# A change to a kernel

A Trainium2 kernel in Tile. Each change is traced through the code before it is run; then its result is given, and at the end why.

## The inputs

From the reference program:

~~~python
D_MODEL = 1024
BATCH = 1
SEQ = 256
DEPTH = 1
MLA_HEADS = 4
QK_NOPE = 128
QK_ROPE = 64
V_HEAD = 128
Q_LORA = 256
KV_LORA = 256
QK_HEAD = QK_NOPE + QK_ROPE
MLA_WIDTH = MLA_HEADS * V_HEAD
HG_HEADS = 4
HG_DK = 128
HG_DV = 128
HG_FDIM = HG_HEADS * HG_DK
HG_WIDTH = HG_HEADS * HG_DV
CHUNK = 64
D_MIX = MLA_WIDTH + HG_WIDTH
D_FF = -(-8 * D_MODEL // (3 * 256)) * 256
PLE_DIM = 256
ROPE_THETA = 10000.0
EPS = 1e-6
Q_BLOCK = 128
IN_SIZES = (Q_LORA, KV_LORA, QK_ROPE, HG_FDIM, HG_FDIM, HG_FDIM, HG_WIDTH, HG_WIDTH)
D_IN = sum(IN_SIZES)
IN_SPLITS = tuple(int(v) for v in np.cumsum(IN_SIZES)[:-1])
HEAD_DIM = 64
MOBA_HEADS = 8
FOX_HEADS = 8
A_WIDTH = MOBA_HEADS * HEAD_DIM
B_WIDTH = FOX_HEADS * HEAD_DIM
ROPE_DIM = HEAD_DIM // 4
ROPE_THETA_2 = 500000.0
MOBA_BLOCK = 256
MOBA_TOPK = 3
MOBA_Q_CHUNK = 64
FORGET_BIAS_CENTER = 3.0
PEER_HEADS = 8
PEER_NKEYS = 128
PEER_NEXPERTS = PEER_NKEYS * PEER_NKEYS
PEER_KEY_DIM = 256
PEER_HALF = PEER_KEY_DIM // 2
def setup_inputs(seed=0):
    out = dict(first_inputs(seed))
    for name, value in second_inputs(seed + 1).items():
        if name != "x":
            out[name + "_2"] = value
    return out
def setup_inputs(seed=0):
    import zlib
    import numpy as np
    out = dict(_drawn_inputs(seed))
    spreads = {}
    factors = {'g_qa': 5.759,
     'g_kva': 4.327,
     'g_qn': 5.474,
     'g_kn': 6.151,
     'lb_param': 5.772,
     'g_ple': 3.817,
     'norm_mix_g_2': 4.812,
     'norm_ffn_g_2': 14.702,
     'norm_final_g_2': 8.003}
    for name, (base, spread) in spreads.items():
        noise = np.random.default_rng([zlib.crc32(name.encode()), seed]).standard_normal(out[name].shape)
        drawn = base * np.exp(spread * noise) if base else spread * noise
        out[name] = __import__('jax').numpy.asarray(drawn.astype(out[name].dtype))
    for name, factor in factors.items():
        out[name] = (out[name] * factor).astype(out[name].dtype)
    return out
~~~

## The kernel

This version passes the check below. Parts that the changes do not touch are left out, as marked.

~~~python
from contextlib import ExitStack
import numpy as np
import concourse.bass as bass
import concourse.tile as tile
from concourse import mybir
F32 = mybir.dt.float32
F32R = mybir.dt.float32r
BF16 = mybir.dt.bfloat16
I32 = mybir.dt.int32
U32 = mybir.dt.uint32
AF = mybir.ActivationFunctionType
OP = mybir.AluOpType
AX = mybir.AxisListType
PSUM = bass.MemoryType.PSUM
DRAM = bass.MemoryType.DRAM
T = 256
D = 1024
EPS = 1e-6
NEG = -(2.0 ** 100)
VC = {}
_o = 0
for _n, _w in (("g_mix", 8), ("g_qa", 2), ("g_kva", 2), ("g_qn", 1), ("g_kn", 1), ("lb", 16), ("g_ffn", 8),
               ("g_ple", 8), ("g_mix2", 8), ("g_ffn2", 8), ("b_forget", 1)):
    VC[_n] = (_o, _o + _w)
    _o += _w
NVEC = _o
CC = {}
_o = 0
for _n, _w in (("ident", 128), ("inv_freq", 32), ("negmask", 256), ("hmask", 128), ("cos2", 16), ("sin2", 16),
               ("sel", 8), ("iota", 128), ("starts", 16), ("dstart", 16), ("iota16", 16)):
    CC[_n] = (_o, _o + _w)
    _o += _w
NCON = _o
ROWS = {"qn": (0, 64), "kn": (64, 128), "hgo": (128, 640), "final": (640, 1664)}
CAND = ((0, 1, 16), (1, 2, 8), (2, 4, 5), (4, 8, 3), (8, 16, 1))
NCAND = sum((b - a) * w for a, b, w in CAND)
STARTS = []
_o = 0
for _a, _b, _w in CAND:
    for _i in range(_a, _b):
        STARTS.append(_o)
        _o += _w
TBLK = 16
CBLK = 8
LAST = 4
HBUF = 64
MAGIC = float(1.5 * 2 ** 23)
def body(tc, a, out, dbg=None):
    nc = tc.nc
    ctx = ExitStack()
    pool = lambda name, bufs=1, **k: ctx.enter_context(tc.tile_pool(name=name, bufs=bufs, **k))
    con = pool("con")
    res = pool("res")
    st = pool("st")
    ps = pool("ps", space=PSUM)
    dram = pool("dram", space=DRAM)
    V = nc.vector
    S = nc.scalar
    G = nc.gpsimd
    PE = nc.tensor
    def pmm():
        return ps.tile([128, 512], F32, name="mm", bufs=3)
    sides = []
    def tick(n):
        for g in list(sides):
            for _ in range(n):
                if next(g, "end") == "end":
                    sides.remove(g)
                    break
    def drain():
        while sides:
            tick(1)
    def unit(ap, shape, pool=False, parts=1, between=None):
        n = int(np.prod(shape))
        raw = st.tile([128, 1024], F32, name="wraw", bufs=4)
        hi = st.tile([128, 1024], F32R, name="whi", bufs=4)
        lo = st.tile([128, 1024], F32R, name="wlo", bufs=4)
        ap = ap.rearrange("p a b -> p (a b)")
        for i in range(parts):
            s = slice(i * n // parts, (i + 1) * n // parts)
            nc.sync.dma_start(raw[:, s], ap[:, s])
            S.activation(hi[:, s], raw[:, s], AF.Copy)
            (G if pool else V).tensor_tensor(lo[:, s], raw[:, s], hi[:, s].bitcast(F32), op=OP.subtract)
            if between is not None:
                between(i)
        v = lambda t: t[:, :n].rearrange("p (a b) -> p a b", a=shape[0])
        return v(hi), v(lo)
    def mm3(o, wh, wl, xh, xl, first, last):
        PE.matmul(o, wl, xh, start=first, stop=False)
        PE.matmul(o, wh, xl, start=False, stop=False)
        PE.matmul(o, wh, xh, start=False, stop=last)
    def prodT(name, n0, n1, kt, cols, x, emit, steps=0, pool=lambda u: False, pre=(), given=None):
        xh, xl = x
        held = []
        pre = list(pre)
        for u in range(n0, n1):
            wh, wl = given if given is not None and u == n0 else unit(a[name][u], (kt, cols), pool(u))
            for c in range(cols // 128):
                p = pmm()
                o = p[:, :T]
                s = slice(c * 128, (c + 1) * 128)
                for k in range(kt):
                    mm3(o, wh[:, k, s], wl[:, k, s], xh[:, k], xl[:, k], k == 0, k == kt - 1)
# ... lines 104 to 111 left out
    def natural(p, wh, wl, x, j, kts, first, last, x0=0):
        xh, xl = x
        s = slice(j * 128, (j + 1) * 128)
        for k in range(kts):
            PE.matmul(p, xl[:, x0 + k, s], wh[:, k], start=first and k == 0, stop=False)
            PE.matmul(p, xh[:, x0 + k, s], wl[:, k], start=False, stop=False)
            PE.matmul(p, xh[:, x0 + k, s], wh[:, k], start=False, stop=last and k == kts - 1)
    def nat512(name, u0, x, emit, steps=0, pre=(), pool=0):
        pj = [pmm(), pmm()]
        pre = list(pre)
        for q in range(4):
            wh, wl = unit(a[name][u0 + q], (2, 512), pool >> q & 1)
            for j in range(2):
                natural(pj[j], wh, wl, x, j, 2, q == 0, q == 3, x0=2 * q)
            if pre:
                pre.pop(0)()
            tick(steps)
        for j in range(2):
            emit(j, pj[j])
    def split(hi, lo, src):
        S.activation(hi, src, AF.Copy)
        V.tensor_tensor(lo, src, hi.bitcast(F32), op=OP.subtract)
    def split_scaled(hi, lo, src, g):
        S.activation(hi, src, AF.Copy, scale=g)
        V.scalar_tensor_tensor(lo, src, g, hi.bitcast(F32), op0=OP.mult, op1=OP.subtract)
    def rstd(r, v, ss, inv, eng=V):
        eng.tensor_scalar(v, ss, inv, EPS, op0=OP.mult, op1=OP.add)
        G.tensor_tensor(r, v, mhalf.to_broadcast([128, int(r.shape[1])]), op=OP.pow)
    class Norm:
        def __init__(self, g):
            self.g = g
            self.h = (res.tile([128, 8, T], F32R, name="hh", bufs=2), res.tile([128, 8, T], F32R, name="hl", bufs=2))
            self.parts = []
            self.r = None
        def add(self, n, x, sq=None):
            split_scaled(self.h[0][:, n], self.h[1][:, n], x, vc(self.g, n))
            whole = sq is not None
            if not whole:
                sq = st.tile([128, T], F32, name="sq", bufs=2)
            if whole and n < 4:
                G.tensor_tensor(sq, x, x, op=OP.mult)
            else:
                S.activation(sq, x, AF.Square)
            if n in (0, 7) or whole and n >= 4:
                self.parts.append(sq)
            else:
                t = st.tile([128, T], F32, name="sqa", bufs=2)
                G.tensor_tensor(t, self.parts[0], sq, op=OP.add)
                self.parts = [t]
        def make(self, bank):
            def sums():
                p = self.p = bank()
                for j in range(2):
                    js = slice(j * 128, (j + 1) * 128)
                    for i, sq in enumerate(self.parts):
                        PE.matmul(p[:, j * 2:j * 2 + 2], sq[:, js], ones[:, 0:2], start=i == 0, stop=i == len(self.parts) - 1)
                v = st.tile([128, 2], F32, name="nv", bufs=2)
                self.rn = res.tile([128, 2], F32, name="rnat", bufs=2)
                rstd(self.rn, v, p[:, 0:4:2], 1.0 / D)
            def spread():
                for j in range(2):
                    PE.matmul(self.p[:, T + j * 128:T + (j + 1) * 128], self.rn[:, j:j + 1].to_broadcast([128, 128]), ident,
                              start=True, stop=True)
                self.r = res.tile([128, T], F32, name="rbc", bufs=2)
                S.activation(self.r, self.p[:, T:], AF.Copy)
            return [sums, spread]
    def show(name, ap):
        if dbg is not None and name in dbg:
            nc.sync.dma_start(dbg[name], ap)
    xa = lambda: res.tile([128, 8, T], F32, name="xa")
    xb = lambda: res.tile([128, 8, T], F32, name="xb")
    k2 = lambda t: t.rearrange("p h t -> p (h t)")
    vec = con.tile([128, NVEC], F32, name="vec")
    nc.sync.dma_start(vec, a["vecs"])
    xT = xa()
    def vc(n, i=0, w=1):
        return vec[:, VC[n][0] + i:VC[n][0] + i + w]
    def cc(n):
        return cst[:, CC[n][0]:CC[n][1]]
    ones = con.tile([128, 128], F32, name="ones")
    G.memset(ones, 1.0)
    mhalf = con.tile([128, 1], F32, name="mhalf")
    G.memset(mhalf, -0.5)
    with tc.tile_pool(name="la", bufs=1) as la, tc.tile_pool(name="pa", bufs=1, space=PSUM) as pa:
        pax = lambda: pa.tile([128, 512], F32, name="ax", bufs=2)
        pay = lambda: pa.tile([128, 512], F32, name="ay", bufs=3)
        p = pay()
        for _ in range(12):
            PE.matmul(p[:, 0:128], ones, ones, start=True, stop=True)
        norm = Norm("g_mix")
        sqx = xb()
        def load_x(i):
            nc.sync.dma_start(xT[:, 2 * i:2 * i + 2], a["xT"][:, 2 * i:2 * i + 2])
            for n in (2 * i, 2 * i + 1):
                norm.add(n, xT[:, n], sqx[:, n])
        unit0 = unit(a["w_in"][0], (8, 128), parts=4, between=load_x)
        cst = con.tile([128, NCON], F32, name="cst")
        nc.sync.dma_start(cst[:, 0:128], a["consts"][:, 0:128])
        h = norm.h
        rows = la.tile([128, 640], F32, name="rows")
        posi = la.tile([128, 2], I32, name="posi")
        ident = cc("ident")
        tabs = {}
        low = la.tile([128, 8], F32, name="low")
        oml = la.tile([128, 8], F32, name="oml")
        rst = la.tile([128, 512], BF16, name="rst", bufs=1)
# ... lines 218 to 220 left out
        def late_loads():
            nc.sync.dma_start(cst[:, 128:], a["consts"][:, 128:])
            nc.sync.dma_start(posi, a["pos"])
            nc.sync.dma_start(rows, a["rows"][:, 0:640].to_broadcast([128, 640]))
        def bounds():
            lb = vc("lb", 0, 16).rearrange("p (r c) -> p r c", r=2)
            lbm = la.tile([128, 8], F32, name="lbm")
            V.tensor_tensor(lbm, lb[:, 0], lb[:, 1], op=OP.max)
            lbe = la.tile([128, 2, 8], F32, name="lbe")
            for r in range(2):
                V.tensor_tensor(lbe[:, r], lb[:, r], lbm, op=OP.subtract)
            S.activation(lbe, lbe, AF.Exp)
            lbs = la.tile([128, 8], F32, name="lbs")
# ... lines 234 to 238 left out
        def tables():
            late_loads()
            pos = la.tile([128, 2], F32, name="pos")
            V.tensor_copy(pos, posi)
            ang = la.tile([128, 2, 32], F32, name="ang")
            V.tensor_tensor(ang, cc("inv_freq")[:, None, :].to_broadcast([128, 2, 32]),
                            pos[:, :, None].to_broadcast([128, 2, 32]), op=OP.mult)
            ang = ang.rearrange("p j f -> p (j f)")
            yield
            for step in (2 * np.pi * 2 ** 11, 2 * np.pi):
                k = la.tile([128, 64], F32, name="redk", bufs=1)
                V.tensor_scalar(k, ang, float(1.0 / step), MAGIC, op0=OP.mult, op1=OP.add)
                V.tensor_scalar(k, k, MAGIC, None, op0=OP.subtract)
                kh = la.tile([128, 64], F32, name="redh", bufs=1)
                V.tensor_scalar(kh, k, 2.0 ** -10, MAGIC, op0=OP.mult, op1=OP.add)
                V.tensor_scalar(kh, kh, MAGIC, 2.0 ** 10, op0=OP.subtract, op1=OP.mult)
                kl = la.tile([128, 64], F32, name="redl", bufs=1)
                V.tensor_tensor(kl, k, kh, op=OP.subtract)
                yield
                lack = 2.4492935982947064e-16 * step / (2 * np.pi)
                for c in _pieces(step) + [lack]:
                    for kk in (kh, kl):
                        t = la.tile([128, 64], F32, name="red", bufs=2)
# ... lines 262 to 265 left out
            sinv = la.tile([128, 2, 32], F32, name="sinv")
            cosv = la.tile([128, 2, 32], F32, name="cosv")
            S.activation(sinv.rearrange("p j f -> p (j f)"), ang, AF.Sin)
            ab = la.tile([128, 64], F32, name="ab")
# ... lines 270 to 273 left out
            for n in ("qn", "kn"):
                g = rows[:, ROWS[n][0]:ROWS[n][1]]
                c = la.tile([128, 2, 2, 32], F32, name="cosg" + n)
                s = la.tile([128, 2, 2, 32], F32, name="sing" + n)
# ... lines 278 to 288 left out
        zh = la.tile([128, 2, 3, 2, T], F32, name="zh")
        cT = la.tile([128, 4, T], F32, name="c4")
        krr = la.tile([128, 2, 64], F32, name="krr")
        vi = la.tile([128, 2, 512], F32, name="vi")
        gz = la.tile([128, 2, 512], F32, name="gz")
        mixT = []
        am = [la.tile([128, 2, 128], F32, name=f"am{i}") for i in range(4)]
        qeb = [la.tile([128, 2, 4, 128], F32, name=f"qeb{d}") for d in range(2)]
# ... lines 297 to 299 left out
        def hgrn():
            sa = res.tile([128, 8, T], F32, name="hh", bufs=2)
            sb = res.tile([128, 8, T], F32, name="hl", bufs=2)
            both = lambda t: t.rearrange("p (d h) t -> p d h t", d=2)
            flat = lambda t: t.rearrange("p d h t -> p (d h t)")
            chunks = lambda t: t.rearrange("p h (c t) -> p (h c) t", t=64)
            qi, ki, ke = both(sa[:, 0:4]), both(sa[:, 4:8]), both(sb[:, 0:4])
            kEn = sb[:, 4:8].rearrange("p (d h) (j v) -> p d (h j) v", d=2, v=128)
            mid, last = (31, 32), (63, 0)
            for hp in range(2):
                while ("z", hp) not in ready:
                    yield
                A, B, C = [la.tile([128, 2, 2, T], F32, name="h" + n) for n in "ABC"]
# ... lines 313 to 324 left out
                for d in range(2):
                    w = slice(None, None, -1 if d else 1)
                    V.tensor_tensor_scan(k2(B[:, d])[:, w], rst, k2(A[:, d])[:, w], 0.0, op0=OP.mult, op1=OP.add)
                bc = [chunks(B[:, d]) for d in range(2)]
                at = lambda d, i: bc[d][:, :, i:i + 1].to_broadcast([128, 8, 64])
                yield
                for d in range(2):
                    V.tensor_tensor(chunks(C[:, d]), bc[d], at(d, mid[d]), op=OP.subtract)
                S.activation(flat(A), flat(C), AF.Exp)
                S.activation(flat(C), flat(C), AF.Exp, scale=-1.0)
# ... lines 335 to 338 left out
                for d in range(2):
                    V.tensor_tensor(chunks(A[:, d]), at(d, last[d]), bc[d], op=OP.subtract)
                S.activation(flat(A), flat(A), AF.Exp)
                S.activation(flat(C), flat(B), AF.Exp)
# ... lines 343 to 348 left out
                for d in range(2):
# ... lines 350 to 352 left out
                    dec = la.tile([128, 2, 4], F32, name=f"dec{d}", bufs=1)
# ... lines 354 to 356 left out
                for d in range(2):
                    for j in range(2):
                        p = pax()
                        ts = slice(j * 128, (j + 1) * 128)
                        for hh in range(2):
                            PE.matmul(p[:, hh * 128:(hh + 1) * 128], ki[:, d, hh, ts], qi[:, d, hh, ts], start=True, stop=True)
                            PE.transpose(p[:, (2 + hh) * 128:(3 + hh) * 128], ke[:, d, hh, ts], ident)
                        pv = p.rearrange("p (h t) -> p h t", h=4)
                        m = am[d * 2 + j]
                        hm = cc("hmask")[:, d * 64:(d + 1) * 64]
                        for s in range(2):
                            r = slice(s * 64, (s + 1) * 64)
                            V.tensor_tensor(m[r, :, r], pv[r, 0:2, r], hm[r, None, :].to_broadcast([64, 2, 64]), op=OP.mult)
                        S.activation(kEn[:, d, 2 * j:2 * j + 2], pv[:, 2:4], AF.Copy)
                        yield
                while "vi" not in ready:
                    yield
                prev = [None, None]
                for n in range(3):
                    for d in range(2):
                        c = n if d == 0 else 3 - n
                        nxt = c + 1 if d == 0 else c - 1
                        p = pax()
                        r = slice((c % 2) * 64, (c % 2) * 64 + 64)
                        for hh in range(2):
                            g = hp * 2 + hh
                            PE.matmul(p[:, hh * 128:(hh + 1) * 128], kEn[r, d, c // 2 * 2 + hh],
                                      vi[r, c // 2, g * 128:(g + 1) * 128], start=True, stop=True)
                        sn = la.tile([128, 2, 128], F32, name=f"state{d}{nxt}")
                        pv = p[:, 0:256].rearrange("p (h v) -> p h v", h=2)
                        if prev[d] is None:
                            S.activation(sn, pv, AF.Copy)
                        else:
                            for hh in range(2):
# ... lines 391 to 396 left out
        def hgrn_out():
            for hp in range(2):
                while ("s", hp) not in ready:
                    yield
                for j in range(2):
                    for hh in range(2):
                        p = pax()
                        g = hp * 2 + hh
                        vs = vi[:, j, g * 128:(g + 1) * 128]
# ... lines 406 to 417 left out
            mixT.extend([res.tile([128, 8, T], F32R, name=n, bufs=2)[:, 0:4] for n in ("hh", "hl")])
            for j in range(2):
                on = la.tile([128, 4, 128], F32, name="on", bufs=1)
                ov = zh[:, :, 0, :, j * 128:(j + 1) * 128]
                sq = la.tile([128, 4, 128], F32, name="tA", bufs=2)
                q4 = lambda t: t.rearrange("p (q h) v -> p q h v", q=2)
                S.activation(q4(sq), ov, AF.Square)
                ss = la.tile([128, 4], F32, name="onss", bufs=2)
                V.tensor_reduce(ss, sq, AX.X, OP.add)
                f = [la.tile([128, 4], F32, name=f"onf{i}", bufs=1) for i in range(2)]
# ... lines 428 to 437 left out
        ssq = la.tile([128, 2, 4], F32, name="ssq")
        ssk = la.tile([128, 2, 4], F32, name="ssk")
        rc = la.tile([128, 2, 2], F32, name="rc")
        r2 = la.tile([128, 2, 2], F32, name="r2")
        cR = xb().bitcast(F32R)
        cRh, cRl = cR[:, 0:4], cR[:, 4:8]
        vm = la.tile([128, 2, 512], F32, name="vm")
        qT = la.tile([128, 4, T], F32, name="qT")
        kT = la.tile([128, 4, T], F32, name="kT")
        qrT = la.tile([128, 2, T], F32, name="qrT")
        krT = la.tile([128, 2, T], F32, name="krT")
        h4 = lambda t: t.rearrange("p (h d) -> p h d", h=4)
        bc4 = lambda t, w: t[:, :, None].to_broadcast([128, 4, w])
        def rope_nat(dst, src, n, j, nh):
            c, s = tabs[n]
            t = la.tile([128, nh, 64], F32, name=f"rp{nh}", bufs=1)
            sw = src.rearrange("p h (b f) -> p h b f", b=2)[:, :, ::-1]
            V.tensor_tensor(t.rearrange("p h (b f) -> p h b f", b=2), sw,
                            s[:, j][:, None].to_broadcast([128, nh, 2, 32]), op=OP.mult)
            cb = c[:, j].rearrange("p b f -> p (b f)")[:, None].to_broadcast([128, nh, 64])
            V.tensor_tensor(dst, src, cb, op=OP.mult)
            V.tensor_tensor(dst, dst, t, op=OP.add)
        def heads_T(src, f, dst, g, js):
            t = la.tile([128, 4, 128], F32, name="qs", bufs=1)
            V.tensor_tensor(t, h4(src), bc4(f, 128), op=OP.mult)
            p = pay()
            for hh in range(4):
                PE.transpose(p[:, hh * 128:(hh + 1) * 128], t[:, hh], ident)
            S.activation(dst[:, :, js], h4(p), AF.Copy, scale=vc(g))
        def pairs_T(src, dst, js):
            p = pay()
            for i in range(2):
                PE.transpose(p[:, i * 128:(i + 1) * 128], src[:, 2 * i:2 * i + 2].rearrange("p h d -> p (h d)"), ident)
            V.tensor_copy(dst[:, :, js], p[:, 0:256].rearrange("p (i t) -> p i t", i=2))
        def latent_stats():
            csq = [la.tile([128, T], F32, name=f"csq{k}") for k in range(2)]
# ... lines 474 to 481 left out
            f = [la.tile([128, 4], F32, name=f"lsf{i}") for i in range(1)]
            rstd(rc.rearrange("p i j -> p (i j)"), f[0], p[:, 0:8:2], 1.0 / 256)
            V.tensor_tensor(r2, rc, rc, op=OP.mult)
        def q_chain(j, pq, pr):
            yield
            js = slice(j * 128, (j + 1) * 128)
            sq = la.tile([128, 4, 192], F32, name="tA", bufs=2)
# ... lines 489 to 492 left out
            f = [la.tile([128, 4], F32, name=f"qf{i}", bufs=1) for i in range(2)]
# ... lines 494 to 496 left out
            t = la.tile([128, 4, 64], F32, name="qrs", bufs=1)
# ... lines 498 to 500 left out
            tr = la.tile([128, 4, 64], F32, name="qrr", bufs=1)
# ... lines 502 to 504 left out
        def k_chain(j, pk):
            yield
            js = slice(j * 128, (j + 1) * 128)
            sq = la.tile([128, 4, 192], F32, name="tA", bufs=2)
            S.activation(sq[:, :, 0:128], h4(pk), AF.Square)
            V.tensor_reduce(ssk[:, j], sq[:, :, 0:128], AX.X, OP.add)
            ksq = la.tile([128, 64], F32, name="ksq", bufs=1)
            krs = la.tile([128, 1], F32, name="krs", bufs=2)
# ... lines 513 to 515 left out
            f = [la.tile([128, 4], F32, name=f"qf{i}", bufs=1) for i in range(2)]
# ... lines 517 to 521 left out
            t1 = la.tile([128, 1, 64], F32, name="krp", bufs=1)
            rope_nat(t1, krr[:, j][:, None], "kn", j, 1)
            tk = la.tile([128, 4, 64], F32, name="krs4", bufs=1)
# ... lines 525 to 527 left out
        def mla_q(pq, pr):
            for j in range(2):
                yield from q_chain(j, pq[j], pr[:, j * 256:(j + 1) * 256])
            ready.add("q")
        def mla_k(pk):
            for j in range(2):
                yield from k_chain(j, pk[j])
            yield from mla()
        def mla():
            scale = float(192 ** -0.5)
            for hp in range(2):
                PT = la.tile([128, 2, 2, T], F32, name="c4")
                for j in range(2):
                    js = slice(j * 128, (j + 1) * 128)
                    mx = la.tile([128, 2], F32, name="mx", bufs=2)
                    sm = la.tile([128, 2], F32, name="sm", bufs=2)
                    pr_ = la.tile([128, 2, T], F32, name="pr", bufs=2)
# ... lines 545 to 573 left out
        def emit_z(n, o):
            if n < 4:
                V.tensor_tensor(cT[:, n], o, nm1.r, op=OP.mult)
                split_scaled(cRh[:, n], cRl[:, n], cT[:, n], vc("g_qa" if n < 2 else "g_kva", n % 2))
                return
            i = n - 4
            t = zh[:, i // 6, i % 6 // 2, i % 2]
            if i % 6 < 4:
                V.tensor_tensor(t, o, nm1.r, op=OP.mult)
            else:
                V.scalar_tensor_tensor(t, o, 0.5, nm1.r, op0=OP.mult, op1=OP.mult)
        nm1 = norm
        steps = nm1.make(pay)
        def first_spread():
            steps[1]()
            bounds()
        def emit_vi(j, p):
            S.activation(vi[:, j], p, AF.Copy, scale=nm1.rn[:, j:j + 1])
        def emit_gz(j, p):
            zg = la.tile([128, 512], F32, name="tA", bufs=2)
            V.tensor_scalar(zg, p, nm1.rn[:, j:j + 1], 0.5, op0=OP.mult, op1=OP.mult)
            S.activation(gz[:, j], zg, AF.Tanh)
            V.scalar_tensor_tensor(gz[:, j], gz[:, j], 1.0, zg, op0=OP.add, op1=OP.mult)
            G.tensor_tensor(gz[:, j], gz[:, j], rows[:, 128:640], op=OP.mult)
# ... lines 598 to 604 left out
        for j in range(2):
            p = pmm()
            natural(p[:, :64], wh, wl, h, j, 8, True, True)
            S.activation(krr[:, j], p[:, :64], AF.Copy, scale=nm1.rn[:, j:j + 1])
        while "tabs" not in ready:
            tick(1)
        wu0, wu1 = unit(a["w_qb0"], (2, 512)), unit(a["w_qb1"], (2, 256))
        pq, pr = [pay(), pay()], pay()
        for j in range(2):
            natural(pq[j], *wu0, (cRh[:, 0:2], cRl[:, 0:2]), j, 2, True, True)
            natural(pr[:, j * 256:(j + 1) * 256], *wu1, (cRh[:, 0:2], cRl[:, 0:2]), j, 2, True, True)
        sides.append(mla_q(pq, pr))
        nat512("w_in_nat", 0, h, emit_vi, 2)
# ... lines 618 to 622 left out
        for j in range(2):
            natural(pk[j], *wu0, (cRh[:, 2:4], cRl[:, 2:4]), j, 2, True, True)
            pv = pmm()
            natural(pv, *wu1, (cRh[:, 2:4], cRl[:, 2:4]), j, 2, True, True)
            S.activation(vm[:, j], pv, AF.Copy, scale=rc[:, 1, j:j + 1])
        sides.append(mla_k(pk))
        prodT("w_in", 10, 16, 8, 128, h, emit_z, 1, pool=lambda u: u % 3 == 1)
        ready.add(("z", 1))
        nat512("w_in_nat", 4, h, emit_gz, 4, pool=4)
        ready.add("gz")
        x1 = xT
        def half(k0, x, emit):
            for n in range(8):
                wh, wl = unit(a["w_o"][n][:, k0:k0 + 4], (4, 128))
                o = pmm()[:, :T]
                for k in range(4):
                    mm3(o, wh[:, k], wl[:, k], x[0][:, k], x[1][:, k], k == 0, k == 3)
                emit(n, o)
                tick(4)
        def emit_a(n, o):
            V.tensor_tensor(x1[:, n], xT[:, n], o, op=OP.add)
        def emit_r(n, o):
            V.tensor_tensor(x1[:, n], x1[:, n], o, op=OP.add)
            norm.add(n, x1[:, n])
# ... lines 647 to 653 left out
    with tc.tile_pool(name="lf", bufs=1) as la, tc.tile_pool(name="pf", bufs=1, space=PSUM) as pf:
        pfx = lambda: pf.tile([128, 512], F32, name="fx", bufs=2)
        n1 = norm
        act = (la.tile([128, 22, T], F32R, name="acth"), la.tile([128, 22, T], F32R, name="actl"))
        hold = {}
        def emit_gu(n, o):
            f, up = n // 2, n % 2
            t = la.tile([128, T], F32, name=f"gu{up}", bufs=2)
            V.tensor_tensor(t, o, n1.r, op=OP.mult)
            if up == 0:
                s = la.tile([128, T], F32, name="gsi", bufs=2)
                S.activation(s, t, AF.Silu)
                hold[0] = s
            else:
                V.tensor_tensor(t, t, hold[0], op=OP.mult)
                split(act[0][:, f], act[1][:, f], t)
# ... lines 670 to 672 left out
        for n in range(8):
            p = pmm()
            for k0, k1 in ((0, 8), (8, 16), (16, 22)):
                wh, wl = unit(a["w_down"][n][:, k0:k1], (k1 - k0, 128))
                for k in range(k1 - k0):
                    kk = k0 + k
                    mm3(p[:, :T], wh[:, k], wl[:, k], act[0][:, kk], act[1][:, kk], kk == 0, kk == 21)
            V.tensor_tensor(x2[:, n], x1[:, n], p[:, :T], op=OP.add)
            norm2.add(n, x2[:, n])
        show("x2", x2)
        pT = la.tile([128, 2, T], F32, name="pT")
        nc.sync.dma_start(pT, a["pT"])
        pR = (la.tile([128, 2, T], F32R, name="pRh"), la.tile([128, 2, T], F32R, name="pRl"))
        split(pR[0], pR[1], pT)
        pp = la.tile([128, 8, T], F32, name="pp")
        def emit_pp(n, o):
            S.activation(pp[:, n], o, AF.Copy, scale=0.5)
        prodT("w_ple_proj", 0, 2, 2, 512, pR, emit_pp)
        x3 = xa()
        norm = Norm("g_mix2")
        def emit_ple(n, o):
            t = la.tile([128, T], F32, name="gu0", bufs=2)
            V.tensor_tensor(t, o, norm2.r, op=OP.mult)
            S.activation(t, t, AF.Tanh, scale=0.5)
            V.scalar_tensor_tensor(t, t, 1.0, pp[:, n], op0=OP.add, op1=OP.mult)
            V.tensor_tensor(x3[:, n], x2[:, n], t, op=OP.add)
            norm.add(n, x3[:, n])
        prodT("w_ple_gate", 0, 8, 8, 128, norm2.h, emit_ple, pre=norm2.make(pfx))
        show("x3", x3)
    with tc.tile_pool(name="lb", bufs=1) as la, tc.tile_pool(name="pb", bufs=1, space=PSUM) as pb:
        psc = lambda: pb.tile([128, 512], F32, name="sc", bufs=2)
        ppt = lambda: pb.tile([128, 512], F32, name="pt", bufs=2)
        pao = lambda: pb.tile([128, 512], F32, name="ao", bufs=1)
        nb = norm
        h = nb.h
        identr = la.tile([128, 128], F32R, name="identr")
        G.tensor_copy(identr, ident)
        negr = la.tile([128, 256], F32R, name="negr")
        G.tensor_copy(negr, cc("negmask"))
        selr = la.tile([128, 8, T], F32R, name="selr")
        V.tensor_copy(selr, cc("sel")[:, :, None].to_broadcast([128, 8, T]))
        cr = la.tile([128, T], F32R, name="cr")
        crn = la.tile([128, T], F32R, name="crn")
        G.memset(cr.bitcast(F32), 0.0)
        def forget():
# ... lines 718 to 721 left out
            fl = la.tile([8, T], F32, name="fl")
            V.tensor_tensor(fl, p[0:8, :T], nb.r[0:8], op=OP.mult)
            V.tensor_scalar(fl, fl, vc("b_forget")[0:8], None, op0=OP.add)
            fa = la.tile([8, T], F32, name="fa")
            V.scalar_tensor_tensor(fa, fl, -1.0, fl, op0=OP.mult, op1=OP.max)
            S.activation(fa, fa, AF.Exp, scale=-1.0)
            S.activation(fa, fa, AF.Ln, bias=ones[0:8, 0:1])
            V.scalar_tensor_tensor(fl, fl, 0.0, fa, op0=OP.min, op1=OP.subtract)
            one8 = la.tile([8, T], F32, name="one8")
            G.memset(one8, 1.0)
            cum = la.tile([8, T], F32, name="cum")
            V.tensor_tensor_scan(cum, one8, fl, 0.0, op0=OP.mult, op1=OP.add)
            V.tensor_scalar(cum, cum, 8.0, None, op0=OP.mult)
            V.tensor_copy(cr[0:8], cum)
            V.tensor_tensor(cr[32:40], cum, cr[0:8].bitcast(F32), op=OP.subtract)
            V.tensor_scalar(crn, cr.bitcast(F32), -1.0, None, op0=OP.mult)
        qk = {nm: la.tile([128, 4, T], F32, name=nm + "T") for nm in ("qa", "ka", "qb", "kb")}
        def emit_nat(nm):
            def emit(j, p):
                t = la.tile([128, 8, 64], F32, name="mq", bufs=2)
                S.activation(t.rearrange("p h d -> p (h d)"), p, AF.Copy, scale=nb.rn[:, j:j + 1])
                c2 = cc("cos2")[:, j * 8:(j + 1) * 8][:, None].to_broadcast([128, 8, 8])
                s2 = cc("sin2")[:, j * 8:(j + 1) * 8][:, None].to_broadcast([128, 8, 8])
                x1_, x2_ = t[:, :, 0:8], t[:, :, 8:16]
                m = [la.tile([128, 8, 8], F32, name=f"mr{i}", bufs=2) for i in range(4)]
# ... lines 747 to 749 left out
                V.tensor_tensor(m[3], x2_, c2, op=OP.mult)
                V.tensor_tensor(x1_, m[0], m[1], op=OP.subtract)
                V.tensor_tensor(x2_, m[2], m[3], op=OP.add)
                p = ppt()
# ... lines 754 to 757 left out
        def emit_qk(n, o):
            V.tensor_tensor(qk["qb" if n < 4 else "kb"][:, n % 4], o, nb.r, op=OP.mult)
        vv = [la.tile([128, 2, 512], F32, name=f"vv{b}") for b in range(2)]
        def emit_vv(b):
            def emit(j, p):
                S.activation(vv[b][:, j], p, AF.Copy, scale=nb.rn[:, j:j + 1])
            return emit
        oT = [(la.tile([128, 4, T], F32R, name=f"oTh{b}"), la.tile([128, 4, T], F32R, name=f"oTl{b}")) for b in range(2)]
        def attention(b):
            q_, k_ = (qk["qa"], qk["ka"]) if b == 0 else (qk["qb"], qk["kb"])
            for j in range(2):
                js = slice(j * 128, (j + 1) * 128)
                W = 128 * (j + 1)
                sm = la.tile([128, 8], F32, name="sm2", bufs=2)
                po = pao()
                def out_head(hh, PT2):
                    for k in range(j + 1):
                        PE.matmul(po[:, hh * 64:(hh + 1) * 64], PT2[:, k], vv[b][:, k, hh * 64:(hh + 1) * 64],
                                  start=k == 0, stop=k == j)
                def scores(hh):
                    rr = slice((hh % 2) * 64, (hh % 2) * 64 + 64)
                    p = psc()
                    PE.matmul(p[:, :W], q_[rr, hh // 2, js], k_[rr, hh // 2, :W], start=True, stop=False)
                    if b == 1:
                        PE.matmul(p[:, :W], cr[:, js], selr[:, hh, :W], start=False, stop=False)
                        PE.matmul(p[:, :W], selr[:, hh, js], crn[:, :W], start=False, stop=False)
                    PE.matmul(p[:, :W], identr, negr[:, 256 - W:], start=False, stop=True)
                    mx = la.tile([128, 1], F32, name="mx2", bufs=4)
                    V.tensor_reduce(mx, p[:, :W], AX.X, OP.max)
                    V.tensor_scalar(mx, mx, -0.125, None, op0=OP.mult)
                    pe = la.tile([128, T], F32, name="pe", bufs=3)
                    S.activation(pe[:, :W], p[:, :W], AF.Exp, bias=mx, scale=0.125, accum_out=sm[:, hh:hh + 1])
                    return pe
                def turn(pe):
                    p = ppt()
                    for k in range(j + 1):
                        PE.transpose(p[:, k * 128:(k + 1) * 128], pe[:, k * 128:(k + 1) * 128], ident)
                    PT2 = la.tile([128, 2, 128], F32, name="PT2", bufs=3)
                    V.tensor_copy(PT2[:, 0:j + 1], p[:, :W].rearrange("p (k t) -> p k t", t=128))
                    return PT2
# ... lines 798 to 808 left out
                o = la.tile([128, 8, 64], F32, name="ob", bufs=2)
# ... lines 810 to 816 left out
        sg = [la.tile([128, 8, T], F32, name=f"sg{b}") for b in range(2)]
        def emit_sg(n, o):
            t = la.tile([128, T], F32, name="sgt", bufs=2)
            V.tensor_tensor(t, o, nb.r, op=OP.mult)
            S.activation(sg[n // 8][:, n % 8], t, AF.Tanh, scale=0.5)
        nat512("w_in2_nat", 0, h, emit_nat("qa"), pre=[lambda: None] + nb.make(ppt))
        forget()
        nat512("w_in2_nat", 4, h, emit_nat("ka"))
# ... lines 825 to 832 left out
        mg = (res.tile([128, 8, T], F32R, name="hh", bufs=2), res.tile([128, 8, T], F32R, name="hl", bufs=2))
        for u in range(4):
            wa = unit(a["w_br"][u * 2], (4, 256))
            wb = unit(a["w_br"][u * 2 + 1], (4, 256))
            for c in range(2):
                n = u * 2 + c
                s = slice(c * 128, (c + 1) * 128)
                ts = []
                for b in range(2):
                    wh, wl = (wa, wb)[b]
# ... lines 843 to 845 left out
                    t = la.tile([128, T], F32, name=f"mt{b}", bufs=2)
                    V.scalar_tensor_tensor(t, sg[b][:, n], 1.0, p[:, :T], op0=OP.add, op1=OP.mult)
                    ts.append(t)
                V.tensor_tensor(ts[0], ts[0], ts[1], op=OP.add)
                split_scaled(mg[0][:, n], mg[1][:, n], ts[0], 0.5)
        x4 = xb()
        norm = Norm("g_ffn2")
        def emit_o2(n, o):
            V.tensor_tensor(x4[:, n], x3[:, n], o, op=OP.add)
            norm.add(n, x4[:, n])
        prodT("w_out", 0, 8, 8, 128, mg, emit_o2, pool=lambda u: u < 2)
        show("x4", x4)
    with tc.tile_pool(name="lp", bufs=1) as la, tc.tile_pool(name="pp", bufs=1, space=PSUM) as pb:
        pax = lambda: pb.tile([128, 512], F32, name="ax", bufs=5)
# ... lines 860 to 862 left out
        sv = la.tile([128, 2, 16, 16], F32, name="sv")
        si = la.tile([128, 2, 16, 16], U32, name="si")
        hs = {}
        def top16(vals, idx, src, tmp):
            V.max(vals[:, 0:8], src)
            V.max_index(idx[:, 0:8], vals[:, 0:8], src)
            V.match_replace(tmp, vals[:, 0:8], src, -3.0e38)
            V.max(vals[:, 8:16], tmp)
            V.max_index(idx[:, 8:16], vals[:, 8:16], tmp)
        def scores(n, q):
            p = pax()
            for j in range(2):
                PE.matmul(p[:, j * 128:(j + 1) * 128], q[:, j * 128:(j + 1) * 128], keys[:, n], start=True, stop=True)
            for j in range(2):
                t = la.tile([128, 128], F32, name="tk", bufs=2)
                top16(sv[:, j, n], si[:, j, n], p[:, j * 128:(j + 1) * 128], t)
        queue = []
        def emit_q(n, o):
            q = la.tile([128, T], F32, name="qh", bufs=3)
            S.activation(q, o, AF.Copy)
            queue.append((n, q))
            if len(queue) > 1:
                scores(*queue.pop(0))
        xn = (res.tile([128, 8, T], F32R, name="hh", bufs=2), res.tile([128, 8, T], F32R, name="hl", bufs=2))
        prodT("w_pq", 0, 16, 8, 128, npr.h, emit_q, 1, pool=lambda u: u % 2 == 0, pre=npr.make(pax))
        scores(*queue.pop(0))
        for n in range(8):
            t = la.tile([128, T], F32, name="xnt", bufs=2)
            G.tensor_tensor(t, x4[:, n], npr.r, op=OP.mult)
            split_scaled(xn[0][:, n], xn[1][:, n], t, vc("g_ffn2", n))
        def experts_in(c, pool=False):
            hi, lo = unit(a["expert_u"][c], (8, 128), pool)
            p = pmm()
            for k in range(8):
                mm3(p[:, :T], hi[:, k], lo[:, k], xn[0][:, k], xn[1][:, k], k == 0, k == 7)
            t = la.tile([128, T], F32, name="hs", bufs=HBUF)
            S.activation(t, p[:, :T], AF.Gelu)
            hs[c] = t
        def ahead(n):
            for _ in range(n):
                if len(hs) < HBUF:
                    experts_in(len(hs), pool=True)
        iaT = la.tile([128, T], BF16, name="iaT")
        ibT = la.tile([128, T], BF16, name="ibT")
        gT = la.tile([128, T], F32, name="gT")
        gd = dram.tile([T // TBLK, 128, 128, TBLK], F32, name="gd")
        with tc.tile_pool(name="lt", bufs=1) as lt:
            for j in range(2):
                V.tensor_scalar(sv[:, j], sv[:, j], npr.rn[:, j:j + 1], None, op0=OP.mult)
            sif = lt.tile([128, 2, 16, 16], F32, name="sif")
# ... lines 913 to 915 left out
            cand = lt.tile([128, 16, NCAND], F32, name="cand")
# ... lines 917 to 923 left out
            best = lt.tile([128, 16, 16], F32, name="best")
            pick = lt.tile([128, 16, 16], U32, name="pick")
            for q in range(16):
                t = lt.tile([128, NCAND], F32, name="tk2", bufs=2)
                top16(best[:, q], pick[:, q], cand[:, q], t)
                if q % 2 == 1:
                    ahead(1)
            gate = lt.tile([128, 16, 16], F32, name="gate")
            V.tensor_tensor(gate, best, best[:, :, 0:1].to_broadcast([128, 16, 16]), op=OP.subtract)
            S.activation(gate, gate, AF.Exp)
            gs = lt.tile([128, 16], F32, name="gs")
# ... lines 935 to 937 left out
            pf = lt.tile([128, 16, 16], F32, name="pf")
            V.tensor_copy(pf, pick)
            dv = lt.tile([128, 16, 16], F32, name="dv")
            V.tensor_copy(dv[:, :, 0:1], si2[:, :, 0, 0:1])
            V.tensor_tensor(dv[:, :, 1:16], si2[:, :, 0, 1:16], si2[:, :, 0, 0:15], op=OP.subtract)
            V.tensor_tensor(dv, dv, cc("dstart")[:, None].to_broadcast([128, 16, 16]), op=OP.add)
            ia = lt.tile([128, 16, 16], F32, name="ia")
            ib = lt.tile([128, 16, 16], F32, name="ib")
            rs = lt.tile([128, 16, 16], F32, name="rs")
            ii = lt.tile([128, 16, 16], I32, name="ii")
            i2 = lt.tile([128, 16, 16], I32, name="i2")
            sh = [128, 2, 16, 16]
            def look_up(dst, table, mult, op):
                for q in range(8):
                    qs = slice(q * 2, q * 2 + 2)
                    m = lt.tile(sh, F32, name="lk", bufs=3)
                    V.tensor_tensor(m, pf[:, qs, :, None].to_broadcast(sh), cc(table)[:, None, None].to_broadcast(sh), op=op)
                    V.tensor_tensor(m, m, mult[:, qs][:, :, None].to_broadcast(sh), op=OP.mult)
                    V.tensor_reduce(dst[:, qs], m, AX.X, OP.add)
                    ahead(1)
            look_up(ia, "starts", dv, OP.is_ge)
            V.tensor_copy(ii, ia)
            V.tensor_scalar(i2, ii, 8, None, op0=OP.arith_shift_right)
            V.tensor_scalar(ii, ii, 255, None, op0=OP.bitwise_and)
            V.tensor_copy(ia, ii)
            V.tensor_copy(rs, i2)
            V.tensor_tensor(pf, pf, rs, op=OP.subtract)
            look_up(ib, "iota16", si2[:, :, 1], OP.is_equal)
            for t, dst in ((ia, iaT), (ib, ibT), (gate, gT)):
                p = pax()
                for j in range(2):
                    PE.transpose(p[:, j * 128:(j + 1) * 128], t[:, j * 8:(j + 1) * 8].rearrange("p h k -> p (h k)"), ident)
                S.activation(dst, p[:, :T], AF.Copy)
        with tc.tile_pool(name="lg", bufs=1) as lt:
            g3 = lt.tile([128, 3, T], BF16, name="g3")
            for k in range(3):
                V.tensor_copy(g3[:, k], gT)
                if k < 2:
                    V.tensor_tensor(gT, gT, g3[:, k], op=OP.subtract)
            iota = lt.tile([128, 128, 4], BF16, name="iota4")
            V.tensor_copy(iota, cc("iota")[:, :, None].to_broadcast([128, 128, 4]))
            ahead(2)
            sq4 = [128, 128, 4]
            for tb in range(T // TBLK):
                gst = res.tile([128, 128, TBLK], F32, name="hh" if tb % 2 == 0 else "hl", bufs=2)
                for t4 in range(0, TBLK, 4):
                    p = pax()
                    ts = slice(tb * TBLK + t4, tb * TBLK + t4 + 4)
                    A = lt.tile(sq4, BF16, name="oA", bufs=2)
                    B = lt.tile(sq4, BF16, name="oB", bufs=3)
                    A3 = lt.tile([128, 3, 128, 4], BF16, name="oA3", bufs=3)
                    V.tensor_tensor(B, iota, ibT[:, None, ts].to_broadcast(sq4), op=OP.is_equal)
                    V.tensor_tensor(A, iota, iaT[:, None, ts].to_broadcast(sq4), op=OP.is_equal)
                    V.tensor_tensor(A3, A[:, None].to_broadcast([128, 3, 128, 4]), g3[:, :, None, ts].to_broadcast([128, 3, 128, 4]),
                                    op=OP.mult)
                    for i in range(4):
                        for k in range(3):
                            PE.matmul(p[:, i * 128:(i + 1) * 128], B[:, :, i], A3[:, k, :, i], start=k == 0, stop=k == 2)
                    S.activation(gst[:, :, t4:t4 + 4].rearrange("p i t -> p t i"), p.rearrange("p (t i) -> p t i", t=4), AF.Copy)
                    if t4 % 8 == 4:
                        ahead(1)
                nc.scalar.dma_start(gd[tb].rearrange("p i t -> p (i t)"), gst.rearrange("p i t -> p (i t)"))
        with tc.tile_pool(name="lv", bufs=1) as lv:
            acc = [pax() for _ in range(4)]
            ahead(HBUF)
            xr = lv.tile([128, 2, D], F32, name="xr")
            fin = lv.tile([128, D], F32, name="fin")
            nc.sync.dma_start(fin, a["rows"][:, 640:1664].to_broadcast([128, D]))
            def prepare(c, gt):
                hi, lo = unit(a["expert_v"][c:c + 1].rearrange("o p d -> p o d"), (1, 1024))
                am = lv.tile([128, T], F32, name="am", bufs=2)
                V.tensor_tensor(am.rearrange("p (b t) -> p b t", t=TBLK), hs[c].rearrange("p (b t) -> p b t", t=TBLK),
                                gt[:, :, c % CBLK], op=OP.mult)
                ah = lv.tile([128, T], F32R, name="ah", bufs=LAST)
                al = lv.tile([128, T], F32R, name="al", bufs=LAST)
                split(ah, al, am)
                return c, hi[:, 0], lo[:, 0], ah, al
            def multiply(j, n, c, hi, lo, ah, al):
                js = slice(j * 128, (j + 1) * 128)
                ns = slice(n * 512, (n + 1) * 512)
                o = acc[j * 2 + n]
                PE.matmul(o, al[:, js], hi[:, ns], start=c == 0, stop=False)
                PE.matmul(o, ah[:, js], lo[:, ns], start=False, stop=False)
                PE.matmul(o, ah[:, js], hi[:, ns], start=False, stop=c == 127)
            def final(j):
                ss = lv.tile([128, 2], F32, name="fss", bufs=2)
                for n in range(2):
                    ns = slice(n * 512, (n + 1) * 512)
                    V.tensor_tensor(xr[:, j, ns], xr[:, j, ns], acc[j * 2 + n], op=OP.add)
                    sq = lv.tile([128, 512], F32, name="fsq", bufs=1)
                    S.activation(sq, xr[:, j, ns], AF.Square, accum_out=ss[:, n:n + 1])
                f = [lv.tile([128, 1], F32, name=f"ff{i}", bufs=2) for i in range(3)]
                for n in range(2):
                    ns = slice(n * 512, (n + 1) * 512)
                    if n == 1:
                        G.tensor_tensor(f[2], ss[:, 0:1], ss[:, 1:2], op=OP.add)
                        rstd(f[0], f[1], f[2], 1.0 / D, G)
                    V.tensor_tensor(xr[:, j, ns], xr[:, j, ns], fin[:, ns], op=OP.mult)
                for n in range(2):
                    ns = slice(n * 512, (n + 1) * 512)
                    if n == 0:
                        V.tensor_scalar(xr[:, j, ns], xr[:, j, ns], f[0], None, op0=OP.mult)
                    else:
                        S.activation(xr[:, j, ns], xr[:, j, ns], AF.Copy, scale=f[0])
                    nc.sync.dma_start(out[j * 128:(j + 1) * 128, ns], xr[:, j, ns])
            gt = None
            group = []
            for c in range(128):
                if c % CBLK == 0:
                    gt = res.tile([128, T // TBLK, CBLK, TBLK], F32, name="hh" if c // CBLK % 2 == 0 else "hl", bufs=2)
                    nc.sync.dma_start(gt.rearrange("p b i t -> p b (i t)"),
                                      gd[:, :, c:c + CBLK].rearrange("b p i t -> p b (i t)"))
                if 8 <= c < 16:
                    n = c - 8
                    p = pmm()
                    for j in range(2):
                        PE.transpose(p[:, j * 128:(j + 1) * 128], x4[:, n, j * 128:(j + 1) * 128], ident)
                    S.activation(xr[:, :, n * 128:(n + 1) * 128], p[:, :T].rearrange("p (j t) -> p j t", j=2), AF.Copy)
                group.append(prepare(c, gt))
                if c < 128 - LAST or c == 127:
# ... lines 1058 to 1067 left out
def _pieces(x):
    got, rest = [], x
    for _ in range(6):
        m, e = np.frexp(rest)
        q = float(np.floor(m * 2 ** 12) * 2.0 ** (int(e) - 12))
        got.append(q)
        rest -= q
    return got
def _cols(w, c):
    k, n = w.shape
    return np.ascontiguousarray(w.reshape(k // 128, 128, n // c, c).transpose(2, 1, 0, 3))
def _kcols(w, kt, c):
    k, n = w.shape
    u = w.reshape(k // 128 // kt, kt, 128, n // c, c).transpose(3, 0, 2, 1, 4)
    return np.ascontiguousarray(u.reshape(-1, 128, kt, c))
def _consts():
    C = np.zeros((128, NCON), np.float32)
    def put(n, v):
        C[:, CC[n][0]:CC[n][1]] = v
# ... lines 1087 to 1093 left out
    an = (np.arange(256, dtype=np.float32)[:, None] * f2[None]).astype(np.float64)
# ... lines 1095 to 1098 left out
    put("sel", sel)
    put("iota", np.broadcast_to(i, (128, 128)))
    st = np.array(STARTS)
    put("starts", np.broadcast_to(st, (128, 16)))
# ... lines 1103 to 1105 left out
def layout(inputs):
    g = {k: np.asarray(v) for k, v in inputs.items()}
    A = {}
    pv = lambda v: v.reshape(-1, 128).T
    A["xT"] = g["x"][0].T.reshape(8, 128, T).transpose(1, 0, 2)
    vecs = np.zeros((128, NVEC), np.float32)
    def put(n, v):
        vecs[:v.shape[0], VC[n][0]:VC[n][1]] = v
# ... lines 1114 to 1158 left out
def kernel(**inputs):
    import concourse.bacc as bacc
    from concourse.bass_utils import run_bass_kernel_spmd
    A = layout(inputs)
    nc = bacc.Bacc("TRN2", target_bir_lowering=False, num_devices=1)
    arrays, aps = {}, {}
    for n, v in A.items():
        arrays[f"in_{n}_dram"] = v
        aps[n] = nc.dram_tensor(f"in_{n}_dram", v.shape, mybir.dt.from_np(v.dtype), kind="ExternalInput").ap()
    out = nc.dram_tensor("out_0_dram", (T, D), F32, kind="ExternalOutput").ap()
# ... lines 1169 to 1173 left out
~~~

## The check

Each version is built for the chip and then run in the instruction-level simulator with its race detector on. The run must end, and the outputs must be finite and agree with the reference within bounds. A version can fail by a data race, a semaphore race, a deadlock, NaN or inf, wrong values, a read of memory that it has not written, or a refusal by the build. The simulator fills memory that was never written with NaN and refuses most reads of bytes that still belong to an earlier tile. Tile gives a tile its slot at its first write; tiles of one tag take their slots in the order in which the code first writes them, while other ready work may be reordered; a deadlock over slots is found when the kernel is built.

## Change 1, to the kernel above

~~~diff
--- before.py
+++ after.py
@@ -41,6 +41,7 @@
         STARTS.append(_o)
         _o += _w
 TBLK = 16
+ONEH = 8
 CBLK = 8
 LAST = 4
 HBUF = 64
@@ -974,28 +975,35 @@
                 V.tensor_copy(g3[:, k], gT)
                 if k < 2:
                     V.tensor_tensor(gT, gT, g3[:, k], op=OP.subtract)
-            iota = lt.tile([128, 128, 4], BF16, name="iota4")
-            V.tensor_copy(iota, cc("iota")[:, :, None].to_broadcast([128, 128, 4]))
+            iota = lt.tile([128, 128, ONEH], BF16, name="iota4")
+            V.tensor_copy(iota, cc("iota")[:, :, None].to_broadcast([128, 128, ONEH]))
             ahead(2)
-            sq4 = [128, 128, 4]
+            sq = [128, 128, ONEH]
             for tb in range(T // TBLK):
                 gst = res.tile([128, 128, TBLK], F32, name="hh" if tb % 2 == 0 else "hl", bufs=2)
-                for t4 in range(0, TBLK, 4):
-                    p = pax()
-                    ts = slice(tb * TBLK + t4, tb * TBLK + t4 + 4)
-                    A = lt.tile(sq4, BF16, name="oA", bufs=2)
-                    B = lt.tile(sq4, BF16, name="oB", bufs=3)
-                    A3 = lt.tile([128, 3, 128, 4], BF16, name="oA3", bufs=3)
-                    V.tensor_tensor(B, iota, ibT[:, None, ts].to_broadcast(sq4), op=OP.is_equal)
-                    V.tensor_tensor(A, iota, iaT[:, None, ts].to_broadcast(sq4), op=OP.is_equal)
-                    V.tensor_tensor(A3, A[:, None].to_broadcast([128, 3, 128, 4]), g3[:, :, None, ts].to_broadcast([128, 3, 128, 4]),
-                                    op=OP.mult)
-                    for i in range(4):
-                        for k in range(3):
-                            PE.matmul(p[:, i * 128:(i + 1) * 128], B[:, :, i], A3[:, k, :, i], start=k == 0, stop=k == 2)
-                    S.activation(gst[:, :, t4:t4 + 4].rearrange("p i t -> p t i"), p.rearrange("p (t i) -> p t i", t=4), AF.Copy)
-                    if t4 % 8 == 4:
-                        ahead(1)
+                for t8 in range(0, TBLK, ONEH):
+                    ts = slice(tb * TBLK + t8, tb * TBLK + t8 + ONEH)
+                    A = lt.tile(sq, BF16, name="oA", bufs=1)
+                    B = lt.tile(sq, BF16, name="oB", bufs=2)
+                    A3 = lt.tile([128, 3, 128, ONEH], BF16, name="oA3", bufs=2)
+                    V.tensor_tensor(B, iota, ibT[:, None, ts].to_broadcast(sq), op=OP.is_equal)
+                    V.tensor_tensor(A, iota, iaT[:, None, ts].to_broadcast(sq), op=OP.is_equal)
+                    V.tensor_tensor(A3, A[:, None].to_broadcast([128, 3, 128, ONEH]),
+                                    g3[:, :, None, ts].to_broadcast([128, 3, 128, ONEH]), op=OP.mult)
+                    for t4 in range(t8, t8 + ONEH, 4):
+                        p = pax()
+                        for i in range(4):
+                            o = p[:, i * 128:(i + 1) * 128]
+                            n = t4 - t8 + i
+                            k0 = 0
+                            if i == 0:
+                                PE.matmul(o, B[:, :, n], A3[:, 0, :, n], start=True, stop=False, skip_group_check=True)
+                                k0 = 1
+                            PE.matmul(o[:, None].to_broadcast([128, 3 - k0, 128]), B[:, :, n], A3[:, k0:, :, n],
+                                      start=False, stop=True, skip_group_check=True)
+                        S.activation(gst[:, :, t4:t4 + 4].rearrange("p i t -> p t i"), p.rearrange("p (t i) -> p t i", t=4), AF.Copy)
+                        if t4 % 8 == 4:
+                            ahead(1)
                 nc.scalar.dma_start(gd[tb].rearrange("p i t -> p (i t)"), gst.rearrange("p i t -> p (i t)"))
         with tc.tile_pool(name="lv", bufs=1) as lv:
             acc = [pax() for _ in range(4)]
~~~

### Trace

1. The hunks in order.
 - A constant `ONEH = 8` is added beside `TBLK = 16`.
 - `iota` (tag `iota4`, pool `lg`) grows from [128,128,4] to [128,128,8] BF16, and its source broadcast follows.
 - `sq4` becomes `sq = [128, 128, ONEH]`.
 - The inner loop becomes an outer loop over `t8` in (0, 8) and an inner loop over `t4`. Tags `oA`, `oB`, `oA3` double in size, with bufs 2/3/3 becoming 1/2/2.
 - The twelve matmuls per bank become five: one [128,128] with `start=True`, one of two repeats, and three of three repeats, each repeated output having a zero step. `skip_group_check=True` is added.
 - The evacuation and `ahead(1)` move into the `t4` loop.

2. Names. `ONEH` is a module constant read inside `body`. `sq`, `n`, `o` and `k0` are assigned at body level. The question is whether a nested function reads one of them as a closure. `final` assigns its own `sq`; `Norm.add` takes `sq` as a parameter; `sums` binds it in its own loop. `ahead(n)` and `multiply(j, n, ...)` take `n`, and `multiply` assigns `o`. Later in the `lv` pool, `n = c - 8` is set before use. `sq4` has no printed use left after the hunk. No printed closure is altered.

3. Space in `lg`, in bytes per partition. `g3` is 3·256·2 = 1536. `iota4` is 128·8·2 = 2048. `oA` is 1·2048, `oB` is 2·2048 = 4096, `oA3` is 2·3·128·8·2 = 12288. The sum is 22016. Before it was 1536+1024+2048+3072+9216 = 16896, so growth is 5120. The question is whether this raises the peak.
 The sibling `lv`, opened after `lg` closes under the same outer pools, holds `xr` 8192, `fin` 4096, `am` 2048, `ah` 4096, `al` 4096 and `fsq` 2048, which is already 24576 bytes. Since 22016 is below 24576, and the enclosing pools are the same, the peak of the earlier version covers the new one.

4. Indices over the loops. For tb=0, t8=0: `ts` is 0:8 and t4 takes 0, 4; n is 0..3 and then 4..7. For t8=8: `ts` is 8:16, t4 is 8, 12, and n = t4-8+i again runs 0..7. For tb=15, t8=8: `ts` is 248:256, the end of T=256. `gst[:, :, t4:t4+4]` covers 0:4, 4:8, 8:12, 12:16, so all 16 columns are written before `nc.scalar.dma_start(gd[tb]...)`. Token tb·16+t4+i matches column n of `B` and `A3`. This mapping equals the old one.

5. `ahead` count. `t4 % 8 == 4` holds at 4 and 12, two calls per tb as before. The count through this loop is 8+16+2+32 = 58, below HBUF=64, and `ahead(HBUF)` tops it up. No `hs` slot is needed beyond 64.

6. Slots. Does `oA` with one buffer block? A of trip m+1 is first written by VectorE after A3 of trip m, the only reader of A of trip m, and that reader comes earlier in the code on the same engine. It closes. `oB` and `oA3` with two buffers: trip m+2 waits for the matmuls of trip m. Those need `pax` slots (five), freed by the ScalarE copies into `gst`. The `gst` slots are freed by the ScalarE-issued DMA of the previous `gst` of that tag. Every wait points backward in code order, so there is no cycle.

7. VectorE operands. `A[:, None].to_broadcast([128,3,128,8])` has free dims [0,3],[8,128],[1,8]; `g3[:, :, None, ts]` has [256,3],[0,128],[1,8]. The rank matches the old one with 8 in place of 4. All operands start at partition 0, so no two inputs start in different quadrants. Values are 0/1 in BF16, and iota up to 127 is exact.

8. Matmul operands. Stationary `B[:, :, n]` is [128,128] BF16 with element step 8. Moving `A3[:, k0:, :, n]` is 128 × 3·128 with steps [1024,3],[8,128], so 384 columns, or 256 for i=0: within 512. Both are BF16 in SBUF. The output names columns i·128..i·128+127 of one 2 KiB bank, the last being 384..511, so the bank is not left. The zero step lies in a free dim; dim 0 still steps one row.

9. Accumulation flags. The Trainium skill's PSUM page says `first_mm` clears bits for the whole bank on the quadrants written. The i=0, k=0 matmul writes 128 partitions, so all four quadrants and all 512 columns are cleared, then columns 0..127 are set. For i=0 the remaining two repeats find the bits set and add k=1 and k=2. For i=1 nothing has set columns 128..255 since the clear, so the first repeat overwrites with k=0, sets the bits, and the next two add. The same goes for i=2 and i=3. Stale contents of an earlier `pax` user are overwritten, not added.

10. Does this need a start on i=1? A start there would clear the bits of columns 0..127 only after their sums are complete, but it would also make every repeat of the same instruction overwrite. The code gives `start=False` there, and gives i=0 its start in a separate one-repeat matmul. So the flags fit the repeated output.

11. Do repeats inside one instruction see bits set by earlier repeats? The Trainium skill's TensorE page says that columns stream one per cycle and results emerge one column per cycle. The PSUM page gives the rule per destination element: "If has_written is true, accumulate". Repeat r of a column comes 128 columns after repeat r-1. Taken element by element, the second write finds the bit set. The skill does not state a measurement with a repeated matmul destination, so an evaluation of the bits once per instruction would leave only the smallest residual, a wrong value. This remains the one open risk.

12. Order of matmuls in the bank. The clear must come before i=1. The skill says matmuls start and complete in program order, and all five touch one tile and bank, so Tile keeps TensorE pairs there in queue order. The ScalarE copy reads all of `p` and waits on the matmuls by the tracked bank dependency, so the evacuation cannot collide with them.

13. Values. The sum k=0, 1, 2 is in the same order as before, over the same three BF16 parts of `gT`. If step 11 holds element by element, the result in `gd` is unchanged.

14. Weighing. Space, slots, indices, names and flags close. No printed line orders a wait forward or leaves bytes unread-before-written. The riskiest new access is the zero-step PSUM output `o[:, None].to_broadcast([128, 3 - k0, 128])`; it closes by `start=False` together with the separate `start=True` matmul at i=0 and the per-element written-bits rule. Forecast: the version passes; the leading alternative is wrong values from the repeated destination, followed by a refusal of that operand.

Verdict before the run: it passes the check (chance of passing: 68 in 100).

### Result

The version was refused by the build.

~~~text
AssertionError: Matmult output 0 (ax_9105): the access pattern [[512, 128], [0, 2], [1, 128]] ([step, count] pairs, steps in elements) names some elements more than once. No semaphore wait can go between two writes of one instruction, and bass does not define which of them stays (an accumulating DMA loses additions). Name each element once, or split the instruction into several, each waiting for the one before to complete.
  line 1178, in kernel: body(tc, aps, out)
  line 1002, in body: PE.matmul(o[:, None].to_broadcast([128, 3 - k0, 128]), B[:, :, n], A3[:, k0:, :, n],
~~~

## Trying a fix

The build refuses the output pattern [[512, 128], [0, 2], [1, 128]] of the matmul at line 1002. The 512 is the row step of a `pax` tile and 128 its partitions; step 0 with count 2 is `3 - k0` at `i == 0`, where `k0 = 1`; the last pair is the 128 columns of `o`. Each element is thus named twice. The same statement would name each three times for `i` 1 to 3. Change 1 set this off with `o[:, None].to_broadcast([128, 3 - k0, 128])`. The repair must issue the three parts as separate matmuls whose outputs name each column once, accumulating in queue order. Only this statement and its `i == 0` companion need changing; the eight-token one-hots, tags and loops can stay.

~~~diff
--- before.py
+++ after.py
@@ -996,10 +996,6 @@
                             o = p[:, i * 128:(i + 1) * 128]
                             n = t4 - t8 + i
-                            k0 = 0
-                            if i == 0:
-                                PE.matmul(o, B[:, :, n], A3[:, 0, :, n], start=True, stop=False, skip_group_check=True)
-                                k0 = 1
-                            PE.matmul(o[:, None].to_broadcast([128, 3 - k0, 128]), B[:, :, n], A3[:, k0:, :, n],
-                                      start=False, stop=True, skip_group_check=True)
+                            for k in range(3):
+                                PE.matmul(o, B[:, :, n], A3[:, k, :, n], start=k == 0, stop=k == 2)
                         S.activation(gst[:, :, t4:t4 + 4].rearrange("p i t -> p t i"), p.rearrange("p (t i) -> p t i", t=4), AF.Copy)
                         if t4 % 8 == 4:
~~~

Every output is now a plain 128-column slice, so the refused pattern is gone. Each group starts at `k == 0`, overwrites its columns and adds two parts; a later group's start clears bits but not finished sums, as in the version that passed. The patch adds no tile: pool `lg` needs 22016 bytes, below the 24576 counted for `lv`. The remaining risk is a fault of the widened one-hot tiles that the early refusal hid, which looks small. Chance of passing: 91 in 100.

The patched version passed the check.

The run confirms that three plain 128-column outputs per token pass the build and the check; nothing was run on a chip. The patch cures the fault for the check: no instruction names an element twice. It gives up the folding into five matmuls per bank; there are twelve again, while the one-hots of width `ONEH` and the moved loops stay. No other repeated output is printed.

## Why change 1 failed

The message states the rule: an output of one instruction may name each element once, since no semaphore wait can go between two writes of that instruction and it is not defined which stays. The per-element `has_written` rule of the PSUM page does not lift it. Before the change each matmul wrote a plain slice of `p` once, and the sum over `k` ran across separate instructions.

On a chip. The build refuses this version, so no program exists and nothing reaches a chip.

The trace in hindsight. Step 8 stopped short. It wrote "so 384 columns, or 256 for i=0: within 512" and "The zero step lies in a free dim; dim 0 still steps one row", which is true but tests only the width of the moving operand and the partition step. It did not compare 384 or 256 named columns with the 128 distinct ones.

Step 11 met the same operand but asked only how the bits act on a second write, carrying the PSUM page's accumulation rule over to repeats inside one matmul. The DMA page's row on a destination that "names an element more than once" is limited to DMAs, yet it was reason to ask whether the builder accepts such an output. Step 14 then called the operand closed although step 11 had left it open, and ranked refusal behind wrong values. Step 9 stated as fact that the repeats of one instruction add, and step 10 that "the flags fit the repeated output"; the message leaves the result of such writes undefined. Step 11's "the one open risk" left out the refusal.

Recounted, the 22016, 16896 and 24576 bytes of step 3 and, over the printed calls, the 58 of step 5 hold. The patched version leaves those tiles and calls as they were.

To carry over. When a change gives an instruction's output a zero-step or overlapping axis, for instance to fold several accumulating matmuls into one, count the distinct output elements against the elements named: the builder refuses an output that names any element more than once, and `start=False` on the matmul did not lift that here.
